# A change to a kernel

A Trainium2 kernel in raw Bass. Each change is traced through the code before it is run; then its result is given, and at the end why.

## The inputs

From the reference program:

~~~python
D_MODEL = 1024
BATCH = 1
SEQ = 2048
DEPTH = 1
GRID_W = 64
CTX_LEN = 256
MIX_W = D_MODEL
HEAD_DIM = 64
GDN_W = MIX_W // 2
HGRN_W = MIX_W - GDN_W
GDN_HEADS = GDN_W // HEAD_DIM
HGRN_HEADS = HGRN_W // HEAD_DIM
CONV_W = 3
CHUNK = 64
D_FF = 4 * D_MODEL
N_MOD = 6
EPS = 1e-6
LB_FLOOR = 1e-30
IN_SIZES = (3 * GDN_W, GDN_W, 4 * GDN_HEADS, HGRN_W, HGRN_W, HGRN_W, HGRN_W, HGRN_W)
N_IN = 4 * GDN_W + 4 * GDN_HEADS + 5 * HGRN_W
kernel_name = 'hybrid_gdn_hgrn2_prefix_dit'
_drawn_inputs = setup_inputs
def setup_inputs(seed: int = 0) -> dict:
    key = jax.random.key(seed)
    ks = jax.random.split(key, 20)
    nrm = lambda k, shape, s: jax.random.normal(k, shape, jnp.float32) * s
    x = nrm(ks[0], (BATCH, SEQ, D_MODEL), 1.0)
    c = nrm(ks[1], (BATCH, D_MODEL), 1.0)
    ctx = nrm(ks[2], (BATCH, CTX_LEN, D_MODEL), 1.0)
    c_ctx = nrm(ks[3], (D_MODEL,), 1.0)
    w_mod = nrm(ks[4], (DEPTH, D_MODEL, N_MOD * D_MODEL), D_MODEL ** -0.5)
    b_mod = nrm(ks[5], (DEPTH, N_MOD * D_MODEL), 0.02)
    norm1_g = 1.0 + nrm(ks[6], (DEPTH, D_MODEL), 0.05)
    norm2_g = 1.0 + nrm(ks[7], (DEPTH, D_MODEL), 0.05)
    w_in = nrm(ks[8], (DEPTH, D_MODEL, N_IN), D_MODEL ** -0.5)
    conv_w = nrm(ks[9], (DEPTH, CONV_W, 3 * GDN_W), CONV_W ** -0.5)
    a_log = jnp.log(jax.random.uniform(ks[10], (DEPTH, 2, GDN_HEADS), jnp.float32, 1.0, 16.0))
    dt_bias = jnp.log(jnp.expm1(jax.random.uniform(ks[11], (DEPTH, 2, GDN_HEADS), jnp.float32, 1e-3, 1e-1)))
    gdn_norm_g = 1.0 + nrm(ks[12], (DEPTH, HEAD_DIM), 0.05)
    hgrn_norm_g = 1.0 + nrm(ks[13], (DEPTH, HEAD_DIM), 0.05)
    lb_logits = nrm(ks[14], (DEPTH, 2, HGRN_W), 0.5)
    w_out = nrm(ks[15], (DEPTH, MIX_W, D_MODEL), MIX_W ** -0.5)
    w_mlp1 = nrm(ks[16], (DEPTH, D_MODEL, D_FF), D_MODEL ** -0.5)
    w_mlp2 = nrm(ks[17], (DEPTH, D_FF, D_MODEL), D_FF ** -0.5)
    final_g = 1.0 + nrm(ks[18], (D_MODEL,), 0.05)
    return {'x': x, 'c': c, 'ctx': ctx, 'c_ctx': c_ctx, 'w_mod': w_mod, 'b_mod': b_mod,
            'norm1_g': norm1_g, 'norm2_g': norm2_g, 'w_in': w_in, 'conv_w': conv_w,
            'a_log': a_log, 'dt_bias': dt_bias, 'gdn_norm_g': gdn_norm_g, 'hgrn_norm_g': hgrn_norm_g,
            'lb_logits': lb_logits, 'w_out': w_out, 'w_mlp1': w_mlp1, 'w_mlp2': w_mlp2, 'final_g': final_g}
def setup_inputs(seed=0):
    import zlib
    import numpy as np
    out = dict(_drawn_inputs(seed))
    spreads = {}
    factors = {'ctx': 6.992, 'c_ctx': 5.646, 'gdn_norm_g': 3.738, 'hgrn_norm_g': 4.815}
    for name, (base, spread) in spreads.items():
        noise = np.random.default_rng([zlib.crc32(name.encode()), seed]).standard_normal(out[name].shape)
        drawn = base * np.exp(spread * noise) if base else spread * noise
        out[name] = __import__('jax').numpy.asarray(drawn.astype(out[name].dtype))
    for name, factor in factors.items():
        out[name] = (out[name] * factor).astype(out[name].dtype)
    return out
~~~

## The kernel

This version passes the check below. Parts that the changes do not touch are left out, as marked.

~~~python
from contextlib import ExitStack
import numpy as np
import concourse.bass as bass
from concourse import mybir
from concourse.alu_op_type import AluOpType as ALU
F32 = mybir.dt.float32
F32R = mybir.dt.float32r
I32 = mybir.dt.int32
ACT = mybir.ActivationFunctionType
AX_X = mybir.AxisListType.X
ds = bass.ds
P = 128
D = 1024
KT = D // P
SEQ, CTX = 2048, 256
TOK = CTX + SEQ
HD = 64
HEADS = 8
PAIRS = HEADS // 2
GRID_W = 64
ROWS = SEQ // GRID_W
CH = 64
NCH = TOK // CH
CCH = CTX // CH
# ... lines 25 to 29 left out
TB = 512
NB = SEQ // TB
EPS = 1e-6
LB_FLOOR = 1e-30
V_BMOD, V_G1, V_G2, V_GF, V_CONV, V_LB, V_GDN, V_HGRN, V_END = 0, 48, 56, 64, 72, 108, 116, 117, 118
# ... lines 35 to 74 left out
def phase_front(nc, e):
# ... lines 76 to 79 left out
    with ExitStack() as ctx:
        def sb(n, s, dt=F32):
            return ctx.enter_context(nc.sbuf_tensor(n, s, dt))
        def sem(n):
            return ctx.enter_context(nc.semaphore("n_" + n))
# ... lines 85 to 93 left out
        pt = ctx.enter_context(nc.psum_tensor("n_pt", [P, 3, 512], F32))
# ... lines 95 to 105 left out
        stored = [sem("st%d" % i) for i in range(3)]
        c_turned, sc_ready, r_turned, cols_ready = sem("c_turned"), sem("sc"), sem("r_turned"), sem("cols")
# ... lines 108 to 112 left out
        turned, copied, u_ready, hi_ready, lo_ready = sem("turned"), sem("copied"), sem("u"), sem("hi"), sem("lo")
# ... lines 114 to 119 left out
        with nc.Block() as block:
            @block.sync
            def _(sp):
# ... lines 123 to 138 left out
                def store(b):
                    for j in range(2):
                        sp.wait_ge(copied, 8 * b + 4 * j + 4)
                        g = 8 * b + 4 * j
                        sp.dma_start(e.xT[4 * j:4 * j + 4, :, (b - 1) * TB:b * TB].rearrange("k p t -> p k t"),
                                     xt[:, g % RING:g % RING + 4, :]).then_inc(stored[g // 4 % 3], 16)
# ... lines 145 to 160 left out
                for i in range(3):
                    sp.wait_ge(stored[i], 16 * len([q for q in range(2, 10) if q % 3 == i]))
# ... lines 163 to 171 left out
            def _(pe):
# ... lines 173 to 197 left out
                nc.tensor.transpose(cc[:, C_SC:C_SC + 16], crow[:, :], e.ident[0:16, 0:16]).then_inc(c_turned, 1)
                pe.wait_ge(sc_ready, 1)
                for k in range(KT):
                    products(k)
                    if k == 1:
                        pe.wait_ge(vec_in, 16 * 10)
                        nc.tensor.transpose(cc[:, 0:V_END], rows[0:V_END, :], e.ident[0:V_END, 0:V_END]).then_inc(r_turned, 1)
# ... lines 205 to 221 left out
            def _(act):
# ... lines 223 to 254 left out
                def copy(b, k):
                    g, n = 8 * b + k, BLOCKS[b][0] * P
                    act.wait_ge(turned, g + 1)
                    if g >= RING:
                        act.wait_ge(u_ready, g - RING + 1)
                        q = (g - RING) // 4
                        if q >= 2:
                            act.wait_ge(stored[q % 3], 16 * len([r for r in range(2, q + 1) if r % 3 == q % 3]))
                    nc.scalar.activation(xt[:, g % RING, 0:n], pt[:, g % 3, 0:n], ACT.Copy).then_inc(copied, 1)
# ... lines 264 to 288 left out
            def _(dve):
# ... lines 290 to 292 left out
                dve.tensor_copy(e.cols[:, :], cc[:, 0:V_END]).then_inc(cols_ready, 1)
# ... lines 294 to 341 left out
                def low(b, k):
# ... lines 343 to 346 left out
                    dve.scalar_tensor_tensor(e.h_lo[b][:, k, :], ur[:, g % UR, 0:n], e.mod[:, s0 + k:s0 + k + 1],
                                             e.h_hi[b][:, k, :].bitcast(F32), ALU.add, ALU.subtract).then_inc(lo_ready, 1)
# ... lines 349 to 355 left out
                dve.tensor_tensor(e.mod[:, 0:16], m[:, 0, :], bm, ALU.add).then_inc(chain, 1)
                dve.tensor_tensor(e.mod[:, 48:64], m[:, 1, :], bm, ALU.add).then_inc(chain, 1)
# ... lines 358 to 380 left out
def phase_project(nc, e):
    with ExitStack() as ctx:
        def sb(n, s, dt=F32):
            return ctx.enter_context(nc.sbuf_tensor(n, s, dt))
        def sem(n):
            return ctx.enter_context(nc.semaphore(n))
# ... lines 387 to 459 left out
        with nc.Block() as block:
            @block.sync
            def _(sp):
                sp.wait_ge(w_lo, 1)
                sp.dma_start(raw[:, 0], win[:, :, P:2 * P]).then_inc(w_in[0], 16)
                def load(m):
                    sp.wait_ge(w_lo, m + 2)
                    sp.dma_start(raw[:, (m + 1) % 2], win[:, :, (m + 2) * P:(m + 3) * P]).then_inc(w_in[(m + 1) % 2], 16)
                def store_ab(dst, rows, src, d):
                    dst = dst.rearrange("c h t -> h c t")
                    for q in range(4):
# ... lines 471 to 473 left out
                        sp.dma_start(dst[:, CCH + n * q:CCH + n * (q + 1)], r[:, 0:n]).then_inc(ab_out, 16)
# ... lines 475 to 483 left out
                def store(m):
# ... lines 485 to 487 left out
                    for h in range(2):
# ... lines 489 to 491 left out
                        sp.dma_start(d[:, NCH:NCH + CCH, :], r[:, 0:CCH]).then_inc(y_out[m % 2], 16)
# ... lines 493 to 572 left out
            def _(pool):
                def load(x):
# ... lines 575 to 579 left out
                for x in range(MC * KT):
# ... lines 581 to 589 left out
                    else:
                        nc.gpsimd.tensor_scalar(w, w, sc, None, ALU.mult).then_inc(m_part, 1)
                        pool.wait_ge(m_part, done + 1)
                        nc.gpsimd.tensor_tensor(macc[:, :], macc[:, :], w, ALU.add).then_inc(m_part, 1)
# ... lines 594 to 600 left out
            def _(act):
# ... lines 602 to 607 left out
                nc.scalar.activation(whi[:, 0].rearrange("p k (q r) -> p k q r", q=4),
                                     raw[:, 0, :, 0:AB_W].unsqueeze(2).to_broadcast([P, KT, 4, AB_W]), ACT.Copy).then_inc(w_hi, 1)
# ... lines 610 to 636 left out
                def silu(m, j):
# ... lines 638 to 641 left out
                    if m < QK:
# ... lines 643 to 645 left out
                        nc.scalar.activation(srow[:, at:at + w], y, ACT.Square).then_inc(sq_ready, 1)
# ... lines 647 to 680 left out
                def one_kind(kind, col, has, b):
                    bl = blocks_of(has)
                    n = len(bl)
                    with act.Fori(0, TILES // 2) as i:
                        for u in range(2):
# ... lines 686 to 688 left out
                            def full(j):
# ... lines 690 to 721 left out
            def _(dve):
# ... lines 723 to 736 left out
                dve.tensor_tensor(g, g, m, ALU.add).then_inc(ab_d, 1)
# ... lines 738 to 742 left out
                dve.memset(m[:, 0:AL:CH], 0.0).then_inc(ab_d, 1)
                dve.wait_ge(ab_d, 5)
                dve.tensor_tensor_scan(ab_c, m, g, 0.0, ALU.mult, ALU.add).then_inc(ab_d, 1)
                dve.wait_ge(ab_d, 6)
                dve.memset(m[:, 0:AL:CH], 1.0).then_inc(ab_d, 1)
                dve.memset(m[:, CH - 1:AL:CH], 0.0).then_inc(ab_d, 1)
                dve.wait_ge(ab_d, 8)
                dve.tensor_tensor_scan(g[:, ::-1], m[:, ::-1], g[:, ::-1], 0.0, ALU.mult, ALU.add).then_inc(ab_d, 1)
                def conv(m, j):
# ... lines 752 to 754 left out
                    lo, hi = (1 if j < 2 else 0), (w - 1 if j in (0, 4) else w)
                    dve.wait_ge(begun, s + 1)
                    dve.scalar_tensor_tensor(y[:, at + lo:at + w], pgf[:, c + lo - 1:c + w - 1], tap(m, 0), y[:, at + lo:at + w],
                                             ALU.mult, ALU.add).then_inc(conv_a, 1)
# ... lines 759 to 761 left out
                    dve.scalar_tensor_tensor(y[:, at:at + hi], pgf[:, c + 1:c + 1 + hi], tap(m, 2), y[:, at:at + hi],
                                             ALU.mult, ALU.add).then_inc(group_free, 1)
# ... lines 764 to 789 left out
                def one_kind(kind, col, has, b):
                    with dve.Fori(0, TILES // 2) as i:
                        for u in range(2):
# ... lines 793 to 795 left out
                            if kind in ("hff", "hfb"):
# ... lines 797 to 801 left out
                                dve.tensor_scalar(yrow[u][:, :], yrow[u][:, :], par[:, 0:1], par[:, 1:2], ALU.mult, ALU.add).then_inc(mul_done, 1)
# ... lines 803 to 805 left out
                            if kind == "hq":
                                dve.wait_ge(act_y, i * 8 + (b.acty + 4 * u + 4))
                                for row in (yrow[u], srow):
                                    dve.tensor_scalar(row[:, 0:SEQ], row[:, 0:SEQ], float(HD) ** -0.5, None, ALU.mult).then_inc(mul_done, 1)
# ... lines 810 to 813 left out
                dve.tensor_tensor(e.mod[:, 16:48], modps, e.cols[:, V_BMOD + 16:V_BMOD + 48], ALU.add).then_inc(m_part, 1)
# ... lines 815 to 819 left out
def phase_gdn(nc, e):
    with nc.cleanup_on_exit(), ExitStack() as ctx:
        def sb(n, s, dt=F32):
            return ctx.enter_context(nc.sbuf_tensor(n, s, dt))
        def sem(n):
            return nc.alloc_semaphore(name=n)
# ... lines 826 to 873 left out
        with nc.Block() as block:
            @block.sync
            def _(sp):
                prime(sp, o_out)
                def load_rows(i, n):
                    for g in range(2):
                        v = e.sgam[g][ds(chunks(i, n)[g], 1)].rearrange("c (a h) t -> h c a t", h=2)
                        for h in range(2):
                            sp.dma_start(grow[h * HD:(h + 1) * HD, g:g + 1],
                                         v[h].unsqueeze(0).to_broadcast([HD, 1, PAIRS, CH])).then_inc(grow_in, 16)
# ... lines 884 to 893 left out
                def store(i, m):
                    sp.wait_ge(o_ready, at(i, m, 1, 2))
                    for g in range(2):
                        sp.dma_start(e.so[g][ds(chunks(i, m)[g], 1)].rearrange("c p a d -> (c p) a d"), o[:, g]).then_inc(o_out, 16)
# ... lines 898 to 1161 left out
            def _(pool):
# ... lines 1163 to 1179 left out
                def take_colb(i, n):
                    st = i + n if i is not None else n
                    nc.gpsimd.tensor_copy(colb[:, :, :, :].unsqueeze(2), colq[:, 3:5, ds(st, 1)])
                    nc.gpsimd.tensor_copy(glb[:, :, :].rearrange("p g (o s) -> p o (g s)", o=1),
                                          glq[:, ds(st, 1)].rearrange("p o g w h -> p o (g w h)")).then_inc(colb_ready, 1)
# ... lines 1185 to 1191 left out
                def body(i, n, a, c, pre):
# ... lines 1193 to 1197 left out
                    if a:
                        pool.wait_ge(tt_half, at(i, n, 1, 1))
                        pool.wait_ge(c_ready, at(i, n, 1, 1))
                        nc.gpsimd.tensor_tensor(tt[:, :, :, :], tt[:, :, :, :], c2[:, :, :, :], ALU.add).then_inc(tt_init, 1)
# ... lines 1202 to 1212 left out
            def _(dve):
# ... lines 1214 to 1231 left out
                def body(i, n, a, c, pre):
# ... lines 1233 to 1276 left out
                    def state():
                        dve.wait_ge(kdvn_done, at(i, m, 1, 1))
                        dve.wait_ge(s1_ready, at(i, m, 1, 1))
                        dve.tensor_tensor(heads_first(s), heads_first(s1), pd[:, :, 1], ALU.add).then_inc(s_ready, 1)
                    def output():
# ... lines 1282 to 1284 left out
                        dve.tensor_tensor(o[:, :, :, :], o1[:, :, :, :], pb[:, :, 0], ALU.add).then_inc(o_ready, 1)
# ... lines 1286 to 1309 left out
def phase_hgrn_context(nc, e):
    with ExitStack() as ctx:
        def sb(n, s, dt=F32):
            return ctx.enter_context(nc.sbuf_tensor(n, s, dt))
        def sem(n):
            return ctx.enter_context(nc.semaphore(n))
# ... lines 1316 to 1319 left out
        load, ones_set, scanned, decayed = sem("c_load"), sem("c_ones"), sem("c_scan"), sem("c_dec")
        turned, copied, summed, taken = sem("c_turned"), sem("c_copied"), sem("c_summed"), sem("c_taken")
        vturned, vcopied = sem("c_vturned"), sem("c_vcopied")
        with nc.Block() as block:
            @block.sync
            def _(sp):
                for dst, src in ((f, e.shf), (k, e.shk), (v, e.shv)):
                    sp.dma_start(dst[:, :, :], src[:, :, 0:CTX].rearrange("h p t -> p h t")).then_inc(load, 16)
            @block.vector
            def _(dve):
                dve.memset(sc[:, :, :], 1.0).then_inc(ones_set, 1)
                dve.wait_ge(ones_set, 1)
                dve.wait_ge(load, 48)
# ... lines 1333 to 1353 left out
            def _(pe):
                pe.wait_ge(load, 48)
# ... lines 1356 to 1380 left out
def phase_hgrn_chunks(nc, e):
    with nc.cleanup_on_exit(), ExitStack() as ctx:
        def sb(n, s, dt=F32):
            return ctx.enter_context(nc.sbuf_tensor(n, s, dt))
        def sem(n):
            return nc.alloc_semaphore(name=n)
# ... lines 1387 to 1403 left out
        py = ctx.enter_context(nc.psum_tensor("b_py", [P, PAIRS, C2], F32))
        const_in, go, load_go, warm = sem("b_const"), sem("b_go"), sem("b_load_go"), sem("b_warm")
        f_in, k_in, q_in, v_in = ([[sem(f"b_{n}_in{g}{p}") for p in range(2)] for g in range(2)] for n in "fkqv")
# ... lines 1407 to 1412 left out
        qdr_ready, stored, gt_done = sems("qdr"), sems("st"), sems("gt")
# ... lines 1414 to 1452 left out
        with nc.Block() as block:
            @block.sync
            def _(sp):
                def load(g, i, m):
# ... lines 1457 to 1471 left out
                    lo, hi = slice(0, HD), slice(HD, P)
# ... lines 1473 to 1483 left out
                    sp.dma_start(qb[g][p][lo], pairs(e.shq, tok)).then_inc(q_in[g][p], 16)
                    sp.dma_start(qb[g][p][hi], pairs(e.shqr, rev)).then_inc(q_in[g][p], 16)
                    sp.dma_start(fb[g][p][lo], heads(e.shf, lo, lat)).then_inc(f_in[g][p], 16)
# ... lines 1487 to 1493 left out
                    sp.dma_start(ks[g][p][lo], heads(e.shk, lo, lat)).then_inc(k_in[g][p], 16)
# ... lines 1495 to 1507 left out
            def _(pe):
                lo, hi = slice(0, HD), slice(HD, P)
                def head(g, i, m):
# ... lines 1511 to 1517 left out
                    pe.wait_ge(q_in[g][p], got(i, m, 32))
# ... lines 1519 to 1604 left out
                def warm_up():
                    idle = px[:, :, :, :].rearrange("p x h d -> p x (h d)")[:, 1, 0:3 * P]
                    for _ in range(10):
                        last = nc.tensor.matmul(idle, e.ident, e.cst[:, :, :], start=True, stop=True)
# ... lines 1609 to 1631 left out
            def _(act):
# ... lines 1633 to 1649 left out
                def tail(g, i, m):
# ... lines 1651 to 1653 left out
                    if i is not None or m:
                        act.wait_ge(stored[g], at(i, m, 32, 0))
                    act.dma_start(e.sqd[0:HD, :, ds(tok, C2)], qp[g][p][0:HD]).then_inc(stored[g], 16)
# ... lines 1657 to 1664 left out
                    act.dma_start(e.sqd[HD:P, :, ds(tok, C2)], qdr[g][hi]).then_inc(stored[g], 16)
# ... lines 1666 to 1688 left out
                for g in range(2):
                    act.wait_ge(stored[g], 32 * NP)
# ... lines 1691 to 1747 left out
            def _(dve):
                def attend(g, i, m, l):
# ... lines 1750 to 1755 left out
                    for which, y in ((1, pf[:, g, :, 0:HD // 2]), (0, pb[:, g, :, 0:HD // 2])):
# ... lines 1757 to 1760 left out
                        last = dve.copy_predicated(half(am[g][p][:, :, :], l, which),
                                                   where.unsqueeze(1).to_broadcast([P, HEADS, n, 1 << l]),
# ... lines 1763 to 1788 left out
                def head(g, i, m):
                    p = m % 2
                    dve.wait_ge(q_in[g][m % 2], got(i, m, 32))
                    dve.wait_ge(f_in[g][m % 2], got(i, m, 32))
                    if i is not None or m >= 2:
                        dve.wait_ge(stored[g], at(i, m, 32, -32))
# ... lines 1795 to 1804 left out
                                level(g, i, j, l)
                        if c and l in (1, 3):
                            tail(l // 2, i, j - 1)
                        if pre and l in (4, 5):
                            head(l - 4, i, j + 1)
                steps(dve, first, body)
def phase_hgrn_states(nc, e):
    NS = NC2 + NL2
    with ExitStack() as ctx:
        def sb(n, s, dt=F32):
            return ctx.enter_context(nc.sbuf_tensor("s_" + n, s, dt))
# ... lines 1816 to 1822 stand in the diff
        yb, gb = sb("yb", [P, 2, SEQ]), sb("gb", [P, 2, SEQ])
# ... lines 1824 to 1830 stand in the diff
            @block.sync
            def _(sp):
                sp.dma_start(pick[:, :], e.consts[:, K_PICK, 0:NB * HEADS]).then_inc(const_in, 16)
                sp.dma_start(spread[:, :, :], e.consts[0:HEADS, K_SPREAD:K_SPREAD + NB, :]).then_inc(const_in, 16)
                for a in range(PAIRS):
                    if a >= 2:
                        sp.wait_ge(full, a - 1)
                    sp.dma_start(qd[:, a % 2], e.sqd[:, 2 * a:2 * a + 2, :]).then_inc(q_in[a % 2], 16)
                    if a >= 2:
                        sp.wait_ge(gated, a - 1)
# ... lines 1841 to 1854 stand in the diff
                eng.tensor_tensor(yb[:, a % 2], yb[:, a % 2], gb[:, a % 2], ALU.mult).then_inc(ready, 1)
            @block.gpsimd
            def _(pool):
                for a in range(PAIRS - 1):
                    gate(pool, a, gated)
            @block.tensor
            def _(pe):
                def outputs(a):
                    pe.wait_ge(q_in[a % 2], 16 * (a // 2 + 1))
                    if a:
                        pe.wait_ge(o_sum, a)
                    pe.wait_ge(ordered, 4 * (a + 1))
                    for c in range(NL2):
                        for x in range(2):
                            last = nc.tensor.matmul(ps[x * HD:x * HD + HD, c * C2:(c + 1) * C2], st[:, (2 * a + x) % 4, c, :],
                                                    qd[:, a % 2, x, c * C2:(c + 1) * C2], start=True, stop=True)
                    last.then_inc(full, 1)
                def sums(a):
                    pe.wait_ge(squared, a + 1)
                    if a:
                        pe.wait_ge(root, a)
                    for b in range(NB):
                        last = nc.tensor.matmul(pn[:, :], pick[:, b * HEADS:(b + 1) * HEADS], sq[:, b * TB:(b + 1) * TB],
                                                start=(b == 0), stop=(b == NB - 1))
                    last.then_inc(normed, 1)
                def spreads(a):
                    pe.wait_ge(inv, a + 1)
                    for b in range(NB):
                        n = NB * a + b
# ... lines 1884 to 1899 left out
            def _(act):
                def order(h):
                    act.wait_ge(scanned, 2 * NL2 * (h // 2 + 1) - 1 + h % 2)
                    if h >= 4:
                        act.wait_ge(full, h // 2 - 1)
                    nc.scalar.activation(st[0:HD, h % 4], e.delta[0:HD, 1:1 + NL2, h, :], ACT.Copy).then_inc(ordered, 1)
                    nc.scalar.activation(st[HD:P, h % 4], e.delta[HD:P, 1:1 + NL2, h, :][:, ::-1], ACT.Copy).then_inc(ordered, 1)
                def square(a):
# ... lines 1908 to 1910 left out
                    nc.scalar.activation(sq[:, :], o[:, a % 2], ACT.Square).then_inc(squared, 1)
                def roots(a):
                    act.wait_ge(normed, a + 1)
                    if a:
                        act.wait_ge(spread_done, NB * a)
# ... lines 1916 to 1935 left out
            def _(dve):
                def scan(a):
                    for t in range(1, 1 + NL2):
                        for x in range(2):
# ... lines 1940 to 1942 left out
                            dve.scalar_tensor_tensor(e.delta[:, t, h, :], e.delta[:, t - 1, h, :], gs[:, t, h:h + 1],
                                                     e.delta[:, t, h, :], ALU.mult, ALU.add).then_inc(scanned, 1)
                def add(a):
                    dve.wait_ge(full, a + 1)
                    if a >= 2:
                        dve.wait_ge(squared, a - 1)
                        dve.wait_ge(done, NB * (a - 1))
                    dve.tensor_tensor(o[:, a % 2], ps[:, :], e.oi[:, a, :], ALU.add).then_inc(o_sum, 1)
# ... lines 1951 to 1953 left out
                def scale(a):
                    cols = TB // ROWS
                    for b in range(NB):
                        n = NB * a + b
                        dve.wait_ge(spread_done, n + 1)
                        if b == 0 and a >= 2:
                            dve.wait_ge(stored[a % 2], 16)
                        dst = yb[:, a % 2].rearrange("p (r c) -> p c r", c=GRID_W)[:, b * cols:(b + 1) * cols, :]
                        dve.scalar_tensor_tensor(dst, o[:, a % 2, b * TB:(b + 1) * TB].rearrange("p (c r) -> p c r", r=ROWS),
                                                 e.cols[:, V_HGRN:V_HGRN + 1], bc[:, n % 3, :].rearrange("p (c r) -> p c r", r=ROWS),
# ... lines 1964 to 1967 left out
                add(0)
                scan(2)
                add(1)
                inverse(0)
                scan(3)
                for a in range(PAIRS):
                    scale(a)
                    if a + 2 < PAIRS:
                        add(a + 2)
# ... lines 1977 to 1979 left out
def phase_hgrn(nc, e):
    with ExitStack() as ctx:
        e.delta = ctx.enter_context(nc.sbuf_tensor("h_delta", [P, NC2 + NL2, HEADS, HD], F32))
        e.gtot = ctx.enter_context(nc.sbuf_tensor("h_gtot", [P, NC2 + NL2, HEADS], F32))
        e.oi = ctx.enter_context(nc.sbuf_tensor("h_oi", [P, PAIRS, SEQ], F32))
        phase_hgrn_context(nc, e)
        phase_hgrn_chunks(nc, e)
        phase_hgrn_states(nc, e)
def phase_merge(nc, e):
    G = TB // CH
    with ExitStack() as ctx:
        def sb(n, s, dt=F32):
# ... lines 1992 to 2003 stand in the diff
            sem("y_" + n) for n in ("add", "sq", "sum", "root", "inv", "scaled", "turned", "gated"))
# ... lines 2005 to 2021 stand in the diff
                        sp.dma_start(e.o_x1[:, 0], e.xT[:, :, 0:TB].rearrange("k p t -> p k t")).then_inc(e.o_x_in[0], 16)
            @block.scalar
            def _(act):
                for b in range(NB):
                    p = b % 2
# ... lines 2027 to 2033 stand in the diff
                    act.dma_start(e.sy[0:PAIRS, :, b * TB:(b + 1) * TB].rearrange("a p t -> p a t"), y[:, p]).then_inc(stored[p], 16)
                for p in range(2):
                    act.wait_ge(stored[p], 16 * NB // 2)
            @block.tensor
            def _(pe):
                for b in range(NB):
                    p = b % 2
                    pe.wait_ge(scaled, b + 1)
                    if b >= 2:
                        pe.wait_ge(gated, b - 1)
                    for c in range(G):
# ... lines 2045 to 2051 stand in the diff
            def _(dve):
# ... lines 2053 to 2059 stand in the diff
                    dve.tensor_reduce(ms[:, :, :], sq[:, :, :, :], AX_X, ALU.add).then_inc(summed, 1)
# ... lines 2061 to 2072 stand in the diff
    with ExitStack() as ctx:
        def sb(n, s, dt=F32):
            return ctx.enter_context(nc.sbuf_tensor(n, s, dt))
        def sem(n):
            return ctx.enter_context(nc.semaphore("o_" + n))
        h_hi, h_lo = sb("o_h_hi", [P, KT, TB], F32R), sb("o_h_lo", [P, KT, TB], F32R)
        f_hi, f_lo = sb("o_f_hi", [P, KT, TB], F32R), sb("o_f_lo", [P, KT, TB], F32R)
        y_hi, y_lo = sb("o_y_hi", [P, KT, TB], F32R), sb("o_y_lo", [P, KT, TB], F32R)
        x1, yraw, raw = e.o_x1, e.o_yraw, e.o_raw
        w_hi, w_lo = sb("o_w_hi", [P, 2, KT, P], F32R), sb("o_w_lo", [P, 2, KT, P], F32R)
        rl, sq, ut = sb("o_rl", [P, 3, TB]), sb("o_sq", [P, 3, TB]), sb("o_ut", [P, 3, TB])
        rt = sb("o_rt", [P, 3, TB])
        st = sb("o_st", [P, 2, D])
# ... lines 2086 to 2088 left out
        pt = ctx.enter_context(nc.psum_tensor("o_pt", [P, 2, TB], F32))
# ... lines 2090 to 2093 left out
        added, rectified, f_sq, f_hi_ready, f_lo_ready = sem("added"), sem("relu"), sem("f_sq"), sem("f_hi"), sem("f_lo")
        sq_ready, sq_used, sq_summed, root, inv = sem("sq"), sem("sq_used"), sem("sq_summed"), sem("root"), sem("inv")
# ... lines 2096 to 2106 left out
        for b in range(NB):
            for j in range(FC):
                group("1", b, j)
                if j == FC - 1 and 1 <= b < NB - 1:
# ... lines 2111 to 2116 left out
        chains = sorted([(place["o", b, 0], "n", b) for b in range(NB)] + [(place["2", b, FC - 1], "f", b) for b in range(NB)])
# ... lines 2118 to 2138 left out
        def y_of(i):
# ... lines 2140 to 2146 left out
        with nc.Block() as block:
            @block.sync
            def _(sp):
# ... lines 2150 to 2156 left out
                def y_load(b, quarters=range(4)):
# ... lines 2158 to 2166 left out
                def store(b, t):
                    n = 4 * b + t
                    sp.wait_ge(staged, 2 * (n + 1))
                    sp.dma_start(e.out[0, n * P:(n + 1) * P, :], st[:, n % 2]).then_inc(out_st[n % 2], 16)
                y_load(0, (0, 1))
                for i in range(LAST):
                    if i + 2 < N:
                        weights(i + 2)
                    if i == 0:
                        y_load(1)
                        x_load(1)
                    if i == 20:
                        y_load(2)
                    if i == 60:
                        y_load(3)
# ... lines 2182 to 2186 left out
                for p in range(2):
                    sp.wait_ge(out_st[p], 16 * SEQ // P // 2)
            @block.gpsimd
            def _(pool):
                for c, (_, kind, b) in enumerate(chains):
                    for s in range(KT):
                        n = KT * c + s
                        pool.wait_ge(sq_ready, n + 1)
                        if s == 0:
                            if c >= 3:
                                _, old, ob = chains[c - 3]
                                if old == "n":
                                    pool.wait_ge(u_ready, KT * (ob + 1))
                                else:
                                    pool.wait_ge(sq_summed, c - 2)
                            nc.gpsimd.tensor_copy(rt[:, c % 3, :], sq[:, n % 3, :]).then_inc(sq_used, 1)
                        else:
                            pool.wait_ge(sq_used, n)
                            nc.gpsimd.tensor_tensor(rt[:, c % 3, :], rt[:, c % 3, :], sq[:, n % 3, :], ALU.add).then_inc(sq_used, 1)
            @block.tensor
            def _(pe):
                def unit(i):
# ... lines 2209 to 2211 left out
                    if i >= 4:
                        if units[i - 4][0] == "1":
                            pe.wait_ge(rectified, rect_no[i - 3])
                        else:
                            pe.wait_ge(added, add_no[i - 3])
# ... lines 2217 to 2240 left out
                def turn(b, t):
                    for g in range(2):
# ... lines 2243 to 2246 left out
                        for k in range(4 * g, 4 * g + 4):
                            last = nc.tensor.transpose(pt[:, g, (k % 4) * P:(k % 4 + 1) * P], x1[:, b % 2, k, t * P:(t + 1) * P], e.ident)
# ... lines 2249 to 2257 left out
            def _(act):
# ... lines 2259 to 2268 left out
                def square(c, s):
                    p, kind, b = chains[c]
                    n = KT * c + s
                    act.wait_ge(added, add_no[p + s + 1])
                    if n >= 3:
                        act.wait_ge(sq_used, n - 2)
                    nc.scalar.activation(sq[:, n % 3, :], x1[:, b % 2, s, :], ACT.Square).then_inc(sq_ready, 1)
# ... lines 2276 to 2289 left out
                def relu(i):
# ... lines 2291 to 2297 left out
                    nc.scalar.activation(f_hi[:, s, :], rl[:, n % 3, :], ACT.Square).then_inc(f_hi_ready, 1)
                def stage(b, t):
                    for g in range(2):
# ... lines 2301 to 2306 left out
                        nc.scalar.activation(st[:, n % 2, g * TB:(g + 1) * TB], pt[:, g, :], ACT.Copy,
# ... lines 2308 to 2311 left out
                for i in range(LAST):
# ... lines 2313 to 2318 left out
                    for b, k in y_of(i):
# ... lines 2320 to 2330 left out
            def _(dve):
# ... lines 2332 to 2334 left out
                def y_split(b, k):
                    hi, lo = y_pair(b)
                    dve.wait_ge(y_hi_ready, KT * b + (FIRST.index(k) if b == 0 else k) + 1)
                    dve.tensor_tensor(lo[:, k, :], yraw[:, k, :], hi[:, k, :].bitcast(F32), ALU.subtract).then_inc(y_lo_ready, 1)
                def add(i):
# ... lines 2340 to 2345 left out
                    else:
                        dve.wait_ge(added, add_no[place["2", b, j - 1] + s + 1] if j else add_no[place["o", b, 0] + s + 1])
                    dve.scalar_tensor_tensor(x, pg[:, i % 4, :], e.mod[:, gate:gate + 1], x, ALU.mult, ALU.add).then_inc(added, 1)
# ... lines 2349 to 2366 left out
                def low(b, k):
                    n = KT * b + k
                    dve.wait_ge(h_hi_ready, n + 1)
                    dve.scalar_tensor_tensor(h_lo[:, k, :], ut[:, n % 3, :], e.mod[:, M_SHIFT2 + k:M_SHIFT2 + k + 1],
                                             h_hi[:, k, :].bitcast(F32), ALU.add, ALU.subtract).then_inc(h_lo_ready, 1)
                def final(c, b, k):
                    dve.wait_ge(sq_ready, KT * c + k + 1)
                    dve.tensor_scalar(x1[:, b % 2, k, :], x1[:, b % 2, k, :], e.cols[:, V_GF + k:V_GF + k + 1],
# ... lines 2375 to 2378 left out
                for i in range(LAST):
                    if i + 1 < N:
                        split(i + 1)
                    for b, k in y_of(i):
# ... lines 2383 to 2394 left out
                    if i < N:
                        if units[i][0] == "1":
                            rest(i)
                        else:
                            add(i)
                    if at_step(i, KT + 2) is not None:
                        inverse(at_step(i, KT + 2))
def phase_tail(nc, e):
    with ExitStack() as ctx:
        def sem(n):
            return ctx.enter_context(nc.semaphore("o_" + n))
# ... lines 2406 to 2412 left out
def program(nc, a):
    e = Env()
    e.x, e.c, e.ctx, e.c_ctx, e.w_mod, e.b_mod = (a[n] for n in ("x", "c", "ctx", "c_ctx", "w_mod", "b_mod"))
# ... lines 2416 to 2419 left out
    with ExitStack() as ctx:
        def dram(n, s):
            return nc.dram_tensor("scr_" + n, s, F32, kind="Internal").ap()
        def sb(n, s, dt=F32):
            return ctx.enter_context(nc.sbuf_tensor(n, s, dt))
        e.xT = dram("xT", [KT, P, SEQ])
        e.skqv = dram("kqv", [P, NCH + CCH, 3 * PAIRS, CH])
        e.sga, e.sgb = dram("ga", [PAIRS, P, SEQ]), dram("gb", [PAIRS, P, SEQ])
        e.shq, e.shqr, e.shv = dram("hq", [PAIRS, P, SEQ]), dram("hqr", [PAIRS, P, SEQ]), dram("hv", [PAIRS, P, TOK])
        e.shf, e.shk = dram("hf", [HEADS, P, TOK]), dram("hk", [HEADS, P, TOK])
        e.sgam, e.sbeta = dram("gam", [2, NCH + CCH, HEADS, CH]), dram("beta", [2, NCH + CCH, HEADS, CH])
        e.sqd, e.sy = dram("qd", [P, HEADS, SEQ]), dram("y", [KT, P, SEQ])
        e.so = dram("o", [2, NCH + CCH, P, PAIRS, HD])
        e.cst = sb("cst", [P, 3, P])
        e.ident, e.ones, e.onebd = e.cst[:, K_ID, :], e.cst[:, K_ONE, :], e.cst[:, K_BD, :]
        e.cols, e.mod, e.gain = sb("cols", [P, V_END]), sb("mod", [P, 64]), sb("gain", [P, 24])
# ... lines 2436 to 2439 left out
        with ExitStack() as hctx:
            e.p_w_in = [hctx.enter_context(nc.semaphore("p_w_in%d" % i)) for i in range(2)]
            e.p_raw = hctx.enter_context(nc.sbuf_tensor("p_raw", [P, 2, KT, P], F32))
            e.h_at = {}
            def token_blocks(name):
                out = []
                for b in range(1 + NB):
                    e.h_at[name + str(b)] = nc.sbuf_base
                    out.append(hctx.enter_context(nc.sbuf_tensor(name + str(b), [P, KT, TB if b else CTX], F32R)))
                return out
            e.h_hi, e.h_lo = token_blocks("h_hi"), token_blocks("h_lo")
# ... lines 2451 to 2456 stand in the diff
          "gdn_norm_g", "hgrn_norm_g", "lb_logits", "w_out", "w_mlp1", "w_mlp2", "final_g"]
def kernel(**inputs):
    import concourse.bacc as bacc
    from concourse.bass_utils import run_bass_kernel_spmd
    nc = bacc.Bacc("TRN2", target_bir_lowering=False, num_devices=1)
    arrays = {n: np.ascontiguousarray(inputs[n]) for n in INPUTS}
    arrays["consts"] = constants()
    a = {n: nc.dram_tensor("in_" + n, v.shape, F32, kind="ExternalInput").ap() for n, v in arrays.items()}
    a["out"] = nc.dram_tensor("out_y", (1, SEQ, D), F32, kind="ExternalOutput").ap()
    program(nc, a)
    r = run_bass_kernel_spmd(nc, [{"in_" + n: v for n, v in arrays.items()}], core_ids=[0])
    return r.results[0]["out_y"]
~~~

## The check

Each version is built for the chip and then run in the instruction-level simulator with its race detector on. The run must end, and the outputs must be finite and agree with the reference within bounds. A version can fail by a data race, a semaphore race, a deadlock, NaN or inf, wrong values, a read of memory that it has not written, or a refusal by the build. The simulator fills memory that was never written with NaN and refuses most reads of bytes that still belong to an earlier tile.

## Change 1, to the kernel above

~~~diff
--- before.py
+++ after.py
@@ -1816,7 +1816,6 @@
         def sem(n):
             return ctx.enter_context(nc.semaphore("s_" + n))
         st = sb("st", [P, 4, NL2, HD])
-        qd = sb("qd", [P, 2, 2, SEQ])
         o, sq = sb("o", [P, 2, SEQ]), sb("sq", [P, SEQ])
         rt, gs = sb("rt", [HEADS, TB]), sb("gs", [P, 1 + NL2, HEADS])
         pick, spread = sb("pick", [P, NB * HEADS]), sb("spread", [HEADS, NB, P])
@@ -1824,7 +1823,13 @@
         ps = ctx.enter_context(nc.psum_tensor("s_ps", [P, SEQ], F32))
         pn = ctx.enter_context(nc.psum_tensor("s_pn", [HEADS, TB], F32))
         bc = ctx.enter_context(nc.psum_tensor("s_bc", [P, 3, TB], F32))
-        q_in, g_in, stored = ([sem(n + "0"), sem(n + "1")] for n in ("q_in", "g_in", "st"))
+        G, at = TB // CH, nc.sbuf_base
+        qd = sb("qd", [P, 2, 2, SEQ])
+        e.y_of = nc.alloc_sbuf_tensor_at("y_of0", [P, G, PAIRS, HD], F32, offset=at)
+        e.y_ob = nc.alloc_sbuf_tensor_at("y_ob0", [P, G, PAIRS, HD], F32, offset=at + 4 * TB * PAIRS)
+        e.y_ga = nc.alloc_sbuf_tensor_at("y_ga0", [P, PAIRS, TB], F32, offset=at + 8 * TB * PAIRS)
+        q_in, g_in = ([sem(n + "0"), sem(n + "1")] for n in ("q_in", "g_in"))
+        stored = e.s_stored
         const_in, decays, scanned, ordered, full, o_sum, squared, normed, root, inv, spread_done, done, gated, gated_last = (
             sem(n) for n in ("const", "gs", "scan", "ord", "full", "o", "sqd", "nrm", "root", "inv", "bc", "done", "gated", "gated_last"))
         with nc.Block() as block:
@@ -1841,14 +1846,17 @@
                     sp.dma_start(gb[:, a % 2], e.sgb[a]).then_inc(g_in[a % 2], 16)
                     if a >= 2:
                         sp.dma_start(e.sy[PAIRS + a - 2], yb[:, a % 2]).then_inc(stored[a % 2], 16)
+                sp.wait_ge(full, PAIRS - 1)
+                for t, d in ((e.y_of, 0), (e.y_ob, 1)):
+                    sp.dma_start(t[:, :, :, :], e.so[d, CCH:CCH + G].rearrange("n p a d -> p n a d")).then_inc(e.y_load[0], 16)
+                sp.wait_ge(full, PAIRS)
+                sp.dma_start(e.y_ga[:, :, :], e.sga[:, :, 0:TB].rearrange("a p t -> p a t")).then_inc(e.y_load[0], 16)
                 for a in range(PAIRS - 2, PAIRS):
                     if a == PAIRS - 1:
                         sp.wait_ge(gated_last, 1)
                     else:
                         sp.wait_ge(gated, a + 1)
                     sp.dma_start(e.sy[PAIRS + a], yb[:, a % 2]).then_inc(stored[a % 2], 16)
-                for p in range(2):
-                    sp.wait_ge(stored[p], 32)
             def gate(eng, a, ready):
                 eng.wait_ge(done, NB * (a + 1))
                 eng.wait_ge(g_in[a % 2], 16 * (a // 2 + 1))
@@ -1992,12 +2000,13 @@
             return ctx.enter_context(nc.sbuf_tensor(n, s, dt))
         def sem(n):
             return ctx.enter_context(nc.semaphore(n))
-        of, ob = sb("y_of", [P, 2, G, PAIRS, HD]), sb("y_ob", [P, 2, G, PAIRS, HD])
+        of = [e.y_of, sb("y_of1", [P, G, PAIRS, HD])]
+        ob = [e.y_ob, sb("y_ob1", [P, G, PAIRS, HD])]
         sq = sb("y_sq", [P, G, PAIRS, HD])
         ms = sb("y_ms", [P, G, PAIRS])
-        ga, y = sb("y_ga", [P, 2, PAIRS, TB]), sb("y_y", [P, 2, PAIRS, TB])
+        ga, y = [e.y_ga, sb("y_ga1", [P, PAIRS, TB])], sb("y_y", [P, 2, PAIRS, TB])
         pt = ctx.enter_context(nc.psum_tensor("y_pt", [P, 2, PAIRS, TB], F32))
-        load = [sem("y_load0"), sem("y_load1")]
+        load = e.y_load
         stored = [sem("y_st0"), sem("y_st1")]
         wo = e.w_out[0]
         added, squared, summed, root, inv, scaled, turned, gated = (
@@ -2005,17 +2014,19 @@
         with nc.Block() as block:
             @block.sync
             def _(sp):
-                for b in range(NB):
+                for b in range(1, NB):
                     p = b % 2
                     if b >= 2:
                         sp.wait_ge(turned, b - 1)
                         sp.wait_ge(gated, b - 1)
                     for t, d in ((of, 0), (ob, 1)):
-                        sp.dma_start(t[:, p], e.so[d, CCH + b * G:CCH + (b + 1) * G].rearrange("n p a d -> p n a d")).then_inc(load[p], 16)
-                    sp.dma_start(ga[:, p], e.sga[:, :, b * TB:(b + 1) * TB].rearrange("a p t -> p a t")).then_inc(load[p], 16)
+                        sp.dma_start(t[p][:, :, :, :], e.so[d, CCH + b * G:CCH + (b + 1) * G].rearrange("n p a d -> p n a d")).then_inc(load[p], 16)
+                    sp.dma_start(ga[p][:, :, :], e.sga[:, :, b * TB:(b + 1) * TB].rearrange("a p t -> p a t")).then_inc(load[p], 16)
                     if b == 1:
                         for i in range(2):
                             sp.dma_start(e.o_raw[:, i], wo[:, i * P:(i + 1) * P].rearrange("(k p) c -> p k c", p=P)).then_inc(e.o_w_in[i], 16)
+                        for q in range(2):
+                            sp.wait_ge(e.s_stored[q], 32)
                         for i in range(PAIRS // 2, PAIRS):
                             sp.dma_start(e.o_yraw[:, 2 * i:2 * i + 2], e.sy[2 * i:2 * i + 2, :, 0:TB].rearrange("k p t -> p k t")
                                          ).then_inc(e.o_y_in[i], 16)
@@ -2027,7 +2038,7 @@
                     act.wait_ge(added, b + 1)
                     if b >= 1:
                         act.wait_ge(summed, b)
-                    nc.scalar.activation(sq[:, :, :, :], of[:, p], ACT.Square).then_inc(squared, 1)
+                    nc.scalar.activation(sq[:, :, :, :], of[p][:, :, :, :], ACT.Square).then_inc(squared, 1)
                     act.wait_ge(summed, b + 1)
                     nc.scalar.activation(ms[:, :, :], ms[:, :, :], ACT.Sqrt, bias=e.eps[:, :], scale=1.0 / HD).then_inc(root, 1)
                     act.wait_ge(gated, b + 1)
@@ -2045,7 +2056,7 @@
                         for a in range(PAIRS):
                             for lo in (0, HD):
                                 last = nc.tensor.matmul(pt[lo:lo + HD, p, a, c * CH:(c + 1) * CH],
-                                                        of[lo:lo + HD, p, c, a, :], e.ident[lo:lo + HD, lo:lo + HD],
+                                                        of[p][lo:lo + HD, c, a, :], e.ident[lo:lo + HD, lo:lo + HD],
                                                         start=True, stop=True)
                     last.then_inc(turned, 1)
             @block.vector
@@ -2053,7 +2064,7 @@
                 for b in range(NB):
                     p = b % 2
                     dve.wait_ge(load[p], 48 * (b // 2 + 1))
-                    dve.tensor_tensor(of[:, p], of[:, p], ob[:, p], ALU.add).then_inc(added, 1)
+                    dve.tensor_tensor(of[p][:, :, :, :], of[p][:, :, :, :], ob[p][:, :, :, :], ALU.add).then_inc(added, 1)
                     dve.wait_ge(squared, b + 1)
                     if b >= 1:
                         dve.wait_ge(scaled, b)
@@ -2061,12 +2072,12 @@
                     dve.wait_ge(root, b + 1)
                     dve.reciprocal(ms[:, :, :], ms[:, :, :]).then_inc(inv, 1)
                     dve.wait_ge(inv, b + 1)
-                    dve.tensor_tensor(of[:, p], of[:, p], ms[:, :, :].unsqueeze(3).to_broadcast([P, G, PAIRS, HD]),
+                    dve.tensor_tensor(of[p][:, :, :, :], of[p][:, :, :, :], ms[:, :, :].unsqueeze(3).to_broadcast([P, G, PAIRS, HD]),
                                       ALU.mult).then_inc(scaled, 1)
                     dve.wait_ge(turned, b + 1)
                     if b >= 2:
                         dve.wait_ge(stored[p], 16 * (b // 2))
-                    dve.scalar_tensor_tensor(y[:, p], pt[:, p], e.cols[:, V_GDN:V_GDN + 1], ga[:, p],
+                    dve.scalar_tensor_tensor(y[:, p], pt[:, p], e.cols[:, V_GDN:V_GDN + 1], ga[p][:, :, :],
                                              ALU.mult, ALU.mult).then_inc(gated, 1)
 def phase_out(nc, e):
     FC = FF // D
@@ -2451,6 +2462,8 @@
             phase_front(nc, e)
             phase_project(nc, e)
         phase_gdn(nc, e)
+        e.s_stored = [ctx.enter_context(nc.semaphore("s_st%d" % i)) for i in range(2)]
+        e.y_load = [ctx.enter_context(nc.semaphore("y_load%d" % i)) for i in range(2)]
         phase_hgrn(nc, e)
         phase_tail(nc, e)
 INPUTS = ["x", "c", "ctx", "c_ctx", "w_mod", "b_mod", "norm1_g", "norm2_g", "w_in", "conv_w", "a_log", "dt_bias",
~~~

### Trace

1. Hunks in diff order.
   - States: `qd` moves to the end of the SBUF allocations. `y_of0`, `y_ob0` and `y_ga0` are placed by address over it. `stored` becomes `e.s_stored`.
   - States, sync queue: two loads after `full` >= 3 and one after `full` >= 4, all on `e.y_load[0]`. The closing waits `stored[p]` >= 32 go.
   - Merge: `of`, `ob` and `ga` become lists (slot 0 preplaced, slot 1 new), and `load = e.y_load`.
   - Merge, sync queue: the loop starts at b=1, and waits `e.s_stored[q]` >= 32 precede the `o_yraw` loads.
   - Merge, scalar, tensor and vector: only the indexing changes.
   - Program: four semaphores are allocated after `phase_gdn`.

2. Do the overlays match the `qd` halves? G = 512/64 = 8. `y_of0` is 8*4*64*4 = 8192 B, and `4 * TB * PAIRS` = 8192. So `y_of` is at+0..8192, `y_ob` is 8192..16384 and `y_ga` is 16384..24576. One `qd` half is 2*2048*4 = 16384 B. `y_of` and `y_ob` fill half 0, and `y_ga` lies in half 1. The size is whole: 24576 <= 32768.

3. Is half 0 free at `sp.wait_ge(full, PAIRS - 1)`? `outputs(a)` increments `full` once, on its last matmul. Half 0 serves a=0 and a=2, so `full`=3 means outputs(2) is done. The Trainium skill's TensorE page says matmuls start and complete in program order, so the last increment covers all earlier reads. The `qd` load of a=2 was waited for through `q_in[0]` >= 32 before those matmuls, so that write has landed too. Half 1 is read last by outputs(3), giving `full`=4, and `y_ga` waits for 4. Both hazards close.

4. Can the new waits deadlock? The sync queue now holds back the stores of a=2 and a=3 until `full`=4. Outputs(3) needs `o_sum` >= 3, `q_in[1]` >= 32 and `ordered` >= 16. The q load of a=3 was issued in the earlier loop. `o_sum`=3 comes from add(2), which follows scale(0) and waits `squared` >= 1 and `done` >= 4. `order(6)` and `order(7)` wait `full` >= 2. Of the store semaphores, scale(2) and scale(3) wait only for `stored[a%2]` >= 16, met by the stores of a=0 and a=1, issued inside the loop for a=2 and a=3. No wait before `full`=4 needs a held store. The driver order of the tensor queue is left out, but no printed wait in it names `stored`. No cycle appears.

5. Does anything need the source data earlier? `e.so` is written in `phase_gdn` and `e.sga` in `phase_project`, both phases before these loads. Their final waits are left out. Nothing between them and the old reads in merge is printed as writing either array.

6. Where do later tensors fall relative to the preplaced ones? Let B be the base on entering `phase_hgrn`. Taking NL2=16 and NC2=2 (C2=128, consistent with `c * C2` over SEQ), `delta` is 18*512*4 = 36864, `gtot` 576 and `oi` 32768, in all 70208. Before `qd` the states add `st` 16384, `o` 16384, `sq` 8192, `rt` 2048, `gs` 544, `pick` 128, `spread` 2048, `yb` 16384 and `gb` 16384: 78496. So at = B+148704.
   - The tail's shared tensors, from their uses: `o_x1` 32768, `o_yraw` 16384, `o_raw` 8192, in all 57344. Their allocation is left out.
   - Merge adds `y_of1`, `y_ob1`, `y_sq` and `y_ga1` at 8192 each, `y_ms` 128 and `y_y` 16384: 49280. The end is B+106624.
   That is 42080 B below `at`. The loads in flight across the phase boundary are not overwritten on these figures.

7. What did the removed `stored` waits protect? They covered two things: `yb` as a source, and `e.sy` as a destination. `yb` starts at B+70208+45728 = B+115936, above the merge end by 9312 B. Could merge write it before the stores finish? By step 6 its tensors end at B+106624, so no printed tensor reaches it. The tail's unseen allocation could shift this only by holding something beyond those three tensors.
   Phase_out may use these bytes, yet the sync queue waits for `e.s_stored[q]` >= 32 inside the merge block, which ends before phase_out starts.

8. Is `e.sy` read early? Merge reads `e.sy[2 * i:2 * i + 2]` for i=2,3, rows 4..7, which are exactly the HGRN rows. The two waits stand directly ahead of them on the same queue. Each semaphore gets two stores, 0 and 2 or 1 and 3: 32. A DMA semaphore proves landing only at the full count, and 32 is the full total. Merge's own stores write rows 0..3, which are disjoint. Read-after-write closes here.

9. Can shared increments meet a wait wrongly? `stored[0]` >= 16 in scale(2): the second store on it is issued only after `gated` >= 3, which follows scale(2), so only one DMA can be in flight. For a=3 the same holds through `gated_last`. `load[0]` >= 48 at b=0 needs all three loads of states. The b=2 loads are issued after `turned` >= 1 and `gated` >= 1, past that wait, and bring it to 96 = 48*(2//2+1). `load[1]`: b=1 gives 48, b=3 gives 96. All exact.

10. Slot reuse in merge: for b=2, `of[0]` is last read by the transposing matmuls (`turned`) and `ga[0]` by `gated`. `ob[0]` is read by the first add, which precedes `gated` on the vector queue, and `gated` depends through `scaled` and `squared` on it. The scalar Square read ended before `squared`. For b=3, `turned` and `gated` >= 2 cover slot 1. Nothing stays open.

11. Operand forms: `of[p][lo:lo+HD, c, a, :]` is the old [64, 64] view at the same start partitions. `ga[p][:, :, :]` is [P, 4, 512], matching `pt[:, p]`. That instruction keeps one PSUM tensor input. DMA destinations step partitions in dim 0. Offsets differ by multiples of 8192, and fp32 alignment holds.

12. Names and lifetimes: `y_load0` and `s_st0` are dropped where they were local, so neither is defined twice. `at` and `G` are local to states, and no printed line there calls `at(...)`. The four semaphores outlive `phase_hgrn_chunks`, whose `cleanup_on_exit` runs while they are still 0 with nothing pending. Peak SBUF in states is unchanged, since `qd` only moved. The Trainium skill does not say how `alloc_sbuf_tensor_at` treats the allocator base.

13. Weighing: no fault was found. The riskiest new access is the early load into the `qd` bytes that lives on into merge. `sp.wait_ge(full, PAIRS - 1)` and `sp.wait_ge(full, PAIRS)` close its write hazard, and the address sums close its lifetime. The late `yb` stores come next, closed by the moved `e.s_stored` waits. The residual doubt lies in the tail's unseen allocations and the placed-allocation helper. The forecast is a pass.

Verdict before the run: it passes the check (chance of passing: 86 in 100).

### Result

The version passed the check. It also gave the right result on a Trainium2 chip.

## Why change 1 passed

A near version failed with a data race:

~~~text
RaceCondition: Single-core race (core 0)
WRITE(y_ob0_13611) without proper synchronization with prior op WRITE(y_of0_13610) that updates y_load0 to 16, but this WRITE only waited on y_load0 >= 0 since its last clear or decrement (2 increments before that are not counted). Both are SDMA packets (numbered per (queue, engine) ring, over the whole run, in the order their producers registered them): prior is packets on HWDGE queue of SP (qSPDynamicHW) engines 0,1,2,3,4,5,6,7,8,9,10,11,12,13,14,15 (#706 on engine 0); current is packets on HWDGE queue of SP (qSPDynamicHW) engines 0,1,2,3,4,5,6,7,8,9,10,11,12,13,14,15 (#707 on engine 0): sam [cut]
[cut]
~~~

From that version to this one:

~~~diff
--- before.py
+++ after.py
@@ -1817,5 +1817,4 @@
             return ctx.enter_context(nc.semaphore("s_" + n))
         st = sb("st", [P, 4, NL2, HD])
-        qd = sb("qd", [P, 2, 2, SEQ])
         o, sq = sb("o", [P, 2, SEQ]), sb("sq", [P, SEQ])
         rt, gs = sb("rt", [HEADS, TB]), sb("gs", [P, 1 + NL2, HEADS])
@@ -1826,7 +1825,8 @@
         bc = ctx.enter_context(nc.psum_tensor("s_bc", [P, 3, TB], F32))
         G, at = TB // CH, nc.sbuf_base
+        qd = sb("qd", [P, 2, 2, SEQ])
         e.y_of = nc.alloc_sbuf_tensor_at("y_of0", [P, G, PAIRS, HD], F32, offset=at)
-        e.y_ob = nc.alloc_sbuf_tensor_at("y_ob0", [P, G, PAIRS, HD], F32, offset=at + 4 * TB * PAIRS // 2)
-        e.y_ga = nc.alloc_sbuf_tensor_at("y_ga0", [P, PAIRS, TB], F32, offset=at + 4 * TB * PAIRS)
+        e.y_ob = nc.alloc_sbuf_tensor_at("y_ob0", [P, G, PAIRS, HD], F32, offset=at + 4 * TB * PAIRS)
+        e.y_ga = nc.alloc_sbuf_tensor_at("y_ga0", [P, PAIRS, TB], F32, offset=at + 8 * TB * PAIRS)
         q_in, g_in = ([sem(n + "0"), sem(n + "1")] for n in ("q_in", "g_in"))
         stored = e.s_stored
@@ -1847,6 +1847,8 @@
                     if a >= 2:
                         sp.dma_start(e.sy[PAIRS + a - 2], yb[:, a % 2]).then_inc(stored[a % 2], 16)
+                sp.wait_ge(full, PAIRS - 1)
                 for t, d in ((e.y_of, 0), (e.y_ob, 1)):
                     sp.dma_start(t[:, :, :, :], e.so[d, CCH:CCH + G].rearrange("n p a d -> p n a d")).then_inc(e.y_load[0], 16)
+                sp.wait_ge(full, PAIRS)
                 sp.dma_start(e.y_ga[:, :, :], e.sga[:, :, 0:TB].rearrange("a p t -> p a t")).then_inc(e.y_load[0], 16)
                 for a in range(PAIRS - 2, PAIRS):
~~~

It could most easily have broken where three DMAs, with no wait between the first two, share one stretch of SBUF. Each slot takes 8192 bytes per partition (8 * 4 * 64 * 4). Here `y_ob0` has offset `at + 4 * TB * PAIRS` = at+8192 and `y_ga0` has `at + 8 * TB * PAIRS` = at+16384, so the slots are disjoint and need no order among themselves.

The near version gave `y_ob0` offset `at + 4 * TB * PAIRS // 2` = at+4096, inside `y_of0`, and `y_ga0` offset at+8192, inside `y_ob0`. Its message names exactly the first pair: the write of `y_ob0` waited only on `y_load0 >= 0` after the write of `y_of0`. The deciding rule is in the message and in the Trainium skill's DMA page: two DMAs on one queue that write the same bytes are not ordered until a completion semaphore is awaited.

This version also moves `qd` to start at `at`, so the slots lie over it. `sp.wait_ge(full, PAIRS - 1)` frees half 0 (bytes 0 to 16383) and `sp.wait_ge(full, PAIRS)` frees half 1, where `y_ga0` starts. In the near version `at` came after `qd`, so its message says nothing of those waits; dropping them here was not run.

The trace in hindsight. Step 2 decided it: sizes of 8192 bytes and starts at 0, 8192 and 16384, the very place where the near version failed. Step 3 closed the overlay on `qd` and step 8 the moved store waits. Step 6 rests on left-out lines: the shapes of `o_x1`, `o_yraw` and `o_raw`, and NL2=16 and NC2=2; steps 7 and 12 lean on it or on unseen builder and cleanup behaviour. The pass settles that the placed allocation builds and that the checker finds no race between these early loads or late stores and merge's accesses; the chip's right result agrees but proves no ordering.

To carry over. When buffers are placed by hand-computed offsets and filled by DMAs with no wait between them, recompute each size in bytes and check that the next offset is at least that far on. If they overlay a live tensor, match each slot to the wait that ends the last read there.
